# A change to a kernel

A Trainium2 kernel in raw Bass. Each change is traced through the code before it is run; then its result is given, and at the end why.

## The inputs

From the reference program:

~~~python
D_MODEL = 2048
BATCH = 1
SEQ = 256
DEPTH = 1
ATTN_HEADS = 8
HEAD_DIM = 128
ATTN_WIDTH = ATTN_HEADS * HEAD_DIM
CONV_WIDTH = D_MODEL // 2
CONV_K = 3
MOBA_BLOCK = 256
MOBA_TOP_K = 3
QUERY_CHUNK = 64
D_FF = 4 * D_MODEL
PLE_DIM = 256
RMS_EPS = 1e-6
IN_SIZES = (ATTN_WIDTH, ATTN_WIDTH, ATTN_WIDTH, CONV_WIDTH, CONV_WIDTH, CONV_WIDTH, D_MODEL, D_MODEL)
IN_COLS = sum(IN_SIZES)
N_MIXERS = 2
N_META = 16
CONV_WIDTH_2 = 31
HEAD_DIM_2 = 64
N_HEADS = D_MODEL // HEAD_DIM_2
N_KV_HEADS = N_HEADS // 8
GROUP = N_HEADS // N_KV_HEADS
WINDOW = 128
BLOCK = 128
N_BUCKETS = 32
MAX_DISTANCE = 128
D_FF_2 = ((8 * D_MODEL + 3 * 256 - 1) // (3 * 256)) * 256
QKV_WIDTH = (N_HEADS + 2 * N_KV_HEADS) * HEAD_DIM_2
LN_EPS = 1e-5
NEG_INF = -1e30
_drawn_inputs = setup_inputs
def setup_inputs(seed=0):
    out = dict(first_inputs(seed))
    for name, value in second_inputs(seed + 1).items():
        if name != "x":
            out[name + "_2"] = value
    return out
def setup_inputs(seed=0):
    import zlib
    import numpy as np
    out = dict(_drawn_inputs(seed))
    spreads = {}
    factors = {'g_q': 8.0,
     'g_k': 8.0,
     'g_ple': 8.0,
     'conv_b_in_2': 4.461,
     'conv_b_dw_2': 2.784,
     'conv_ln_g_2': 4.317,
     'conv_ln_b_2': 4.998,
     'conv_b_out_2': 3.063,
     'norm_mix_pre_2': 4.579,
     'norm_mix_post_2': 5.173,
     'norm_ffn_pre_2': 4.368,
     'norm_ffn_post_2': 6.367}
    for name, (base, spread) in spreads.items():
        noise = np.random.default_rng([zlib.crc32(name.encode()), seed]).standard_normal(out[name].shape)
        drawn = base * np.exp(spread * noise) if base else spread * noise
        out[name] = jnp.asarray(drawn.astype(out[name].dtype))
    for name, factor in factors.items():
        out[name] = (out[name] * factor).astype(out[name].dtype)
    return out
~~~

## The kernel

This version passes the check below. Parts that the changes do not touch are left out, as marked.

~~~python
from contextlib import ExitStack
import concourse.bass as bass
from concourse import mybir
F32 = mybir.dt.float32
F32R = mybir.dt.float32r
ALU = mybir.AluOpType
ACT = mybir.ActivationFunctionType
AX_X = mybir.AxisListType.X
ds = bass.ds
P = 128
D = 2048
T = 256
KT = D // P
# ... lines 14 to 19 left out
TM = T + META
# ... lines 21 to 25 left out
RING = 4
# ... lines 27 to 32 left out
DVE_TAPS = TAPS2 - PE_TAPS
DVE_LAST = TAPS2 - PE_LAST
# ... lines 35 to 38 left out
XSLOTS = 4
def plan():
# ... lines 41 to 47 left out
    at, hp, unit = {}, 0, 0
    for name, n, per in sizes:
        at[name] = (hp, unit)
# ... lines 51 to 53 left out
def two_block_kernel(nc, io, out):
    at, _, UNITS = plan()
    with ExitStack() as ctx:
        def sb(name, shape, dt=F32, where=ctx):
            return where.enter_context(nc.sbuf_tensor(name, shape, dt))
        def sem(name):
            return ctx.enter_context(nc.semaphore(name))
        r = sb("r", [P, KT, T])
        A = sb("A", [P, KT, 2 * TM], F32R)
# ... lines 63 to 67 left out
        cross = sb("cross", [P, 2, T])
# ... lines 69 to 72 left out
        root = sb("root", [P, 2 * T])
# ... lines 74 to 89 left out
        gp = ctx.enter_context(nc.psum_tensor("gp", [P, 4, 512], F32))
        xp = ctx.enter_context(nc.psum_tensor("xp", [P, 4, 512], F32))
        ones = ones_r[:].bitcast(F32)
        sq_parts = B[:, KT - 2:KT, :]
        def part(M, which, i, n, meta=0):
            a = which * (TM if M is A else T) + meta
            return M[:, i:i + n, a:a + T] if isinstance(i, int) else M[:, ds(i, n), a:a + T]
        def both_parts(M, kt):
            return M[:, kt, :].rearrange("p (a t) -> p a t", a=2)[:, :, 0:T]
        def x_home(c):
            return [xp[:, 2:4, :], gp[:, 2:4, :], xp[:, 0:2, :], xp[:, 2:4, :]][c].rearrange("p a (b t) -> p (a b) t", b=2)
# ... lines 101 to 120 left out
        U = area(KT * LEN2 + KT * T, KT, T)
# ... lines 122 to 125 left out
        tile_squares = [root, cross[:].rearrange("p m t -> p (m t)")]
        v_mean, four_mean_sq = sq[:, T:2 * T], var[:, T:2 * T]
        ln_rstd = xp[:, 3, 0:T]
        rt = work[:, KT * T:KT * T + 2 * D].rearrange("p (a d) -> p a d", a=2)
# ... lines 130 to 137 stand in the diff
            vec[name] = (0, 16 * row)
        vec["b_in"], vec["b_dw"], vec["ln_g"], vec["ln_b"] = (0, 48), (0, 80), (0, 96), (0, 112)
        for row, name in enumerate(["b_out", "mix_pre", "mix_post", "ffn_pre", "ffn_post"]):
            vec[name] = (1, 16 * row)
        vec["g_q"], vec["g_k"], vec["w_conv"] = (1, 80), (1, 81), (1, 82)
        def col(name, i):
            half, c = vec[name]
            return gv[:, half, ds(c + i, 1)]
        loaded = [sem(f"loaded{i}") for i in range(RING)]
        hi_ready, lo_ready, unit_used = sem("hi_ready"), sem("lo_ready"), sem("unit_used")
        cross_out, evacuated = sem("cross_out"), sem("evacuated")
# ... lines 149 to 157 left out
        r_updated, r_hi, r_ready = sem("r_updated"), sem("r_hi"), sem("r_ready")
# ... lines 159 to 182 left out
        mean_ready, ln_normed, ln_silu, ln_hi, ln_ready = (sem("mean_ready"), sem("ln_normed"), sem("ln_silu"),
                                                           sem("ln_hi"), sem("ln_ready"))
        last_sq, gained = sem("last_sq"), sem("gained")
        r_turned, rt_copied, f_turned = sem("r_turned"), sem("rt_copied"), sem("f_turned")
# ... lines 187 to 192 stand in the diff
        def tiles(w):
            return w.rearrange("o (k p) n -> p (o k) n", p=P)
        W = {n: tiles(io[n]) for n in ("w_in", "w_attn_out", "w_conv_out", "w_o", "w_up", "w_down", "w_ple_gate",
                                       "w_ple_proj", "conv_w_in_2", "conv_w_out_2", "ffn_w_gate_2", "ffn_w_up_2",
# ... lines 197 to 199 left out
        def _(sp):
            def load(n, slot, src, first=False):
                if not first:
                    sp.wait_ge(lo_ready, n - RING + 1)
                dst = stage[:, slot, :].rearrange("p (k n) -> p k n", k=src.shape[1])
                sp.dma_start(dst, src).then_inc(loaded[slot], 16)
            def panel(n0, slot0, w, row0, rows, c):
                for u in range(rows // 4):
                    load(n0 + u, (slot0 + u) % RING, w[:, row0 + 4 * u:row0 + 4 * u + 4, ds(c, HPW)])
            def panels(phase, w, its, col0, first_it=0, row0=0):
                n0 = at[phase][1]
# ... lines 211 to 213 left out
            def pairs(phase, wa, ca, wb, cb, its):
                n0 = at[phase][1]
# ... lines 216 to 218 left out
            def half_panels(phase, w):
                n0 = at[phase][1]
# ... lines 221 to 244 left out
            with sp.Fori(0, 4) as rnd:
# ... lines 246 to 249 left out
                with sp.Fori(0, 4) as it:
                    for j in range(2):
                        for u in range(4):
                            load(at["down0"][1] + 64 * rnd + 8 * it + 4 * j + u, u,
                                 W["w_down"][:, ds(rnd * KT + 4 * u, 4), ds(it * (2 * HPW) + j * HPW, HPW)])
            panels("gate", W["w_ple_gate"], 4, 0)
            with sp.Fori(0, 8) as it:
                for j in range(2):
                    for u in range(4):
                        k0 = 8 * (u // 2)
                        load(at["conv2"][1] + 8 * it + 4 * j + u, u,
                             W["conv_w_in_2"][:, k0:k0 + 8, ds((2 * it + j) * P + (u % 2) * D, P)])
            panels("out2", W["conv_w_out_2"], 4, 0)
            for rnd, n in enumerate((8, 8, 6)):
# ... lines 264 to 266 left out
                else:
                    n0 = at["back2"][1]
# ... lines 269 to 275 left out
                if pool_blocks:
                    sp.wait_ge(out_ready, pool_blocks)
                sp.dma_start(out.rearrange("b (a p) d -> p (b a) d", p=P)[:, :, 512 * c:512 * c + 512],
                             ot[:, :, 512 * c:512 * c + 512]).then_inc(stored, 16)
# ... lines 280 to 293 stand in the diff
                        for m in range(2):
                            c = k * HPW + m * P
                            hi, lo = whi[:, slot, c:c + P], wlo[:, slot, c:c + P]
                            bank = gp[:, 2 * j + m, :]
                            nc.tensor.matmul(bank.rearrange("p (a t) -> p a t", a=2), hi, both_parts(M, kt),
                                             start=first, stop=False)
                            done = nc.tensor.matmul(bank[:, T:2 * T], lo, M[:, kt, 0:T], start=False, stop=last)
                    done.then_inc(unit_used, 1)
# ... lines 302 to 319 stand in the diff
            pe.wait_ge(gain_loaded, 16)
            nc.tensor.transpose(xp[:, 1, 0:KT], first_gain, ident[0:KT, 0:KT]).then_inc(vec_turned, 1)
            def turn_x(c):
                pe.wait_ge(x_loaded[c], 16)
                if c == 2:
                    pe.wait_ge(vec_ready, 1)
                if c == 3:
                    pe.wait_ge(h1_ready, 4)
                    pe.wait_ge(evacuated, 1)
# ... lines 329 to 418 left out
            nc.tensor.matmul(xp[:, 1, 0:META], ones, meta_acc, start=True, stop=True).then_inc(meta_sum, 1)
            pe.wait_ge(p_ready, 1)
            hp0, n0 = at["ple"]
            for u in range(4):
                pe.wait_ge(lo_ready, n0 + u + 1)
                for j in range(2):
                    pe.wait_ge(evacuated, XSLOTS + hp0 + 2 * u + j - 1)
# ... lines 426 to 432 left out
                    done.then_inc([ple_half, unit_used][j], 1)
# ... lines 434 to 444 left out
            def conv2(i, j, after=None):
                hp0, n0 = at["conv2"]
                for u in range(4):
                    pe.wait_ge(lo_ready, n0 + 4 * i + u + 1)
                    if u == 0:
                        pe.wait_ge(evacuated, XSLOTS + hp0 + i - 1)
                    o = gp[:, 2 * j + u % 2, 0:TM]
                    for k in range(8):
                        kt = 8 * (u // 2) + k
                        first, last = kt == 0, kt == KT - 1
                        if u % 2 == 0:
                            pe.wait_ge(r_ready, 32 + kt + 1)
# ... lines 457 to 460 left out
                    done.then_inc(unit_used, 1)
                    for f in (after or {}).get(u, ()):
                        f()
            def taps(i, half, free=True):
                def f():
                    pe.wait_ge(evacuated, XSLOTS + at["conv2"][0] + i + 1)
# ... lines 467 to 476 left out
            def sum_for_centre():
                pe.wait_ge(first_added, 1)
                pe.wait_ge(var_ready, 4)
                nc.tensor.matmul(xp[:, 0, 0:T], ones, acc[:, 0:T], start=True, stop=False)
                nc.tensor.matmul(xp[:, 0, 0:T], ones, acc[:, T:2 * T], start=False, stop=True).then_inc(centre_sum, 1)
            conv2(0, 0, {3: [lambda: column_sums(3)]})
# ... lines 483 to 487 left out
            pe.wait_ge(evacuated, XSLOTS + at["conv2"][0] + 16)
# ... lines 489 to 497 left out
            nc.tensor.matmul(xp[:, 0, 0:T], ones, acc[:, 0:T], start=True, stop=False)
            nc.tensor.matmul(xp[:, 2, 0:T], ones, sq[:, 0:T], start=True, stop=False)
            pe.wait_ge(v_ready, 16)
            nc.tensor.matmul(xp[:, 0, 0:T], ones, V[:, KT - 1, :], start=False, stop=True).then_inc(last_sum, 1)
            pe.wait_ge(ln_sq, 9)
            nc.tensor.matmul(xp[:, 2, 0:T], ones, cross[:, 1, :], start=False, stop=True).then_inc(stat_ready, 1)
# ... lines 504 to 510 stand in the diff
                body("back0", it, B, (glu_ready, 0, 2))
            with pe.Fori(0, 8) as it:
                body("glu1", it, A, (r_ready, 48, 4))
            with pe.Fori(0, 4) as it:
                body("back1", it, B, (glu_ready, 8, 2))
            with pe.Fori(0, 6) as it:
                body("glu2", it, A, (r_ready, 48, 4))
# ... lines 518 to 523 left out
            hp0, n0 = at["back2"]
            with pe.Fori(0, 2) as it:
                for j in range(4):
                    step(hp0 + 4 * it + j, j % 2, n0 + 12 * it + 3 * j, B, 0, 3, 3 * j, (glu_ready, 16, 2))
            pe.wait_ge(rt_copied, 1)
            turn_r(1)
            def turn_f(t, c, kt_end):
                for kt in range(4 * c, kt_end):
                    k = kt % 4
                    done = nc.tensor.transpose((gp if t else xp)[:, c, k * P:k * P + P], F[:, kt, t * P:t * P + P], ident[:])
                return done
            pe.wait_ge(evacuated, XSLOTS + hp0 + 8)
            pe.wait_ge(gained, 15)
# ... lines 537 to 539 left out
            for part_of in range(2):
                if part_of:
                    pe.wait_ge(last_sq, 2)
# ... lines 543 to 551 left out
            pe.wait_ge(gained, 16)
# ... lines 553 to 556 left out
        def _(act):
            def take_hi(n, q, slot):
                act.wait_ge(loaded[slot], 16 * q + 16)
                if not isinstance(n, int) or n >= RING:
                    act.wait_ge(unit_used, n - RING + 1)
                nc.scalar.activation(whi[:, slot, :], stage[:, slot, :], ACT.Copy).then_inc(hi_ready, 1)
            def convert(n0, q0, units=4, slot0=0):
                for u in range(units):
                    if not isinstance(n0, int) or n0 + u + RING < UNITS:
                        take_hi(n0 + u + RING, q0 + 1 + (slot0 + u) // RING, (slot0 + u) % RING)
            def take_cross(hp, j, units_done, waited=None, bias=None):
                act.wait_ge(*(waited or (unit_used, units_done)))
                act.wait_ge(evacuated, XSLOTS + hp)
                if bias is None:
                    nc.scalar.activation(cross[:], gp[:, 2 * j:2 * j + 2, T:2 * T], ACT.Copy).then_inc(cross_out, 1)
                else:
                    for m in range(2):
                        last = nc.scalar.activation(cross[:, m, :], gp[:, 2 * j + m, T:2 * T], ACT.Identity, bias=bias(m))
                    last.then_inc(cross_out, 1)
            def body(phase, it, tail, units=None):
                hp0, n0 = at[phase]
                for j in range(2):
                    n = n0 + 8 * it + 4 * j
                    for u in range(4):
                        take_hi(n + RING + u, n0 // RING + 2 * it + j + 1, u)
                        if units and 4 * j + u in units:
                            for f in units[4 * j + u]:
                                f()
                    take_cross(hp0 + 2 * it + j, j, n + 4)
                    tail(it, j)
            def none(it, j):
                pass
            def root_of(k):
                act.wait_ge(inverse_ready, k + 1)
                nc.scalar.activation(root[:, 0:T], root[:, 0:T], ACT.Sqrt).then_inc(root_ready, 1)
            def apply_gain(src, gain, k, h, done):
                if isinstance(h, int) and h == 7:
                    act.wait_ge(last_sq, done)
                else:
                    act.wait_ge(acc_ready, 9 * k + h + 2)
                for m in range(2):
                    t = src[:, ds(2 * h + m, 1), :]
                    last = nc.scalar.activation(t, t, ACT.Copy, scale=col(gain, 2 * h + m))
                last.then_inc(gained, 1)
            def last_squares(src):
                nc.scalar.activation(root[:].rearrange("p (m t) -> p m t", m=2), src[:, KT - 2:KT, :],
                                     ACT.Square).then_inc(last_sq, 1)
            act.dma_start(first_gain, io["g_mix"].rearrange("o (k p) -> (o k) p", p=P)).then_inc(gain_loaded, 16)
            act.wait_ge(vec_turned, 1)
            nc.scalar.activation(gv[:, 0, 0:KT], xp[:, 1, 0:KT], ACT.Copy).then_inc(vec_ready, 1)
            act.wait_ge(vec_ready, 1)
            def hi_of_x(c):
                act.wait_ge(x_turned, c + 1)
                for kk in range(4):
                    nc.scalar.activation(A[:, 4 * c + kk, 0:T], x_home(c)[:, kk, :], ACT.Copy,
                                         scale=col("g_mix", 4 * c + kk)).then_inc(x_hi, 1)
# ... lines 613 to 721 left out
            def hi_of_r(c0, M, gain, hp, meta=0):
                act.wait_ge(r_updated, c0 + hp + 1)
                for m in range(2):
                    nc.scalar.activation(part(M, 0, 2 * hp + m, 1, meta), r[:, ds(2 * hp + m, 1), :], ACT.Copy,
                                         scale=col(gain, 2 * hp + m)).then_inc(r_hi, 1)
# ... lines 727 to 744 left out
            def ffn1(rnd, last):
                hp0, n0 = at["up0"]
                with act.Fori(0, 4) as it:
                    for j in range(2):
# ... lines 749 to 752 left out
                        nc.scalar.activation(part(A, 0, 4 * it + 2 * j, 2), s[:, j, :, 0:T], ACT.Copy).then_inc(up_hi, 1)
# ... lines 754 to 771 left out
            nc.scalar.activation(A[:, :, 0:META], metaT, ACT.Copy).then_inc(meta_hi, 1)
            with act.Fori(1, 4) as it:
                body("gate", it, gate_tail)
            def gates(i):
                act.wait_ge(c2_normed, i + 1)
                nc.scalar.activation(s[:, i % 2, 0, :], gp[:, 2 * (i % 2) + 1, 0:TM], ACT.Sigmoid,
                                     bias=col("b_in", KT + i)).then_inc(c2_sig, 1)
            def diagonals(i):
                if i >= 2:
                    act.wait_ge(pe_tapped, i - 1)
                for a in range(PE_TAPS):
                    nc.scalar.activation(diag[:, PE_TAPS * (i % 2) + a, :], ident[:], ACT.Copy,
                                         scale=taps2[:, i, DVE_TAPS + a:DVE_TAPS + a + 1]).then_inc(diag_ready, 1)
            def last_diagonals(a, b):
                for t in range(a, b):
                    nc.scalar.activation(diag_last[:, t, :], ident[:], ACT.Copy,
                                         scale=taps2[:, KT - 1, DVE_LAST + t:DVE_LAST + t + 1]).then_inc(diag_last_ready, 1)
            def bias_minus_centre(i):
                if i > FIRST_CENTRED:
                    act.wait_ge(tap_done, DVE_TAPS * (i - 1) + 1)
                nc.scalar.activation(minus_centre, centre, ACT.Identity, scale=-1.0, bias=col("b_dw", i)).then_inc(bias_ready, 1)
            def squares_of_v(h):
# ... lines 794 to 799 left out
                nc.scalar.activation(tile_squares[h % 2].rearrange("p (m t) -> p m t", m=2), V[:, 2 * h:2 * h + 2, :],
                                     ACT.Square).then_inc(ln_sq, 1)
            def last_squares_of_v(i):
                act.wait_ge(v_ready, i + 1)
                act.wait_ge(ln_sq_added, 6)
                nc.scalar.activation(cross[:, i - 14, :], V[:, i, :], ACT.Square).then_inc(ln_sq, 1)
# ... lines 806 to 808 left out
            for i in range(16):
# ... lines 810 to 815 left out
                if i == 7:
                    act.wait_ge(centre_sum, 1)
                    nc.scalar.activation(centre, xp[:, 0, 0:T], ACT.Copy, scale=1.0 / (CENTRE_TILES * P)).then_inc(centre_ready, 1)
# ... lines 819 to 838 left out
            for c in range(8):
# ... lines 840 to 842 left out
                for m in range(2):
                    kt = 2 * c + m
                    nc.scalar.activation(xp[:, c % 3, m * T:m * T + T], V[:, kt, :], ACT.Silu, scale=col("ln_g", kt),
                                         bias=col("ln_b", kt)).then_inc(ln_silu, 1)
                act.wait_ge(ln_silu, 2 * c + 2)
                nc.scalar.activation(part(B, 0, 2 * c, 2), xp[:, c % 3, :].rearrange("p (m t) -> p m t", m=2),
                                     ACT.Copy).then_inc(ln_hi, 1)
            hp0, n0 = at["out2"]
            def out2(it, first=False):
                for j in range(2):
                    n = n0 + 8 * it + 4 * j
                    convert(n, n0 // RING + 2 * it + j)
                    take_cross(hp0 + 2 * it + j, j, n + 4, bias=lambda m: col("b_out", 4 * it + 2 * j + m))
# ... lines 856 to 870 stand in the diff
                                         scale=col("ffn_pre", 2 * h + m)).then_inc(post_gained, 1)
# ... lines 872 to 877 stand in the diff
                    if j == 1:
                        c = hp_done + it
                        act.wait_ge(glu_normed, c + 1)
                        nc.scalar.activation(root[:].rearrange("p (m t) -> p m t", m=2), s[:, 0, :, 0:T],
                                             ACT.Sigmoid).then_inc(glu_sig, 1)
                        act.wait_ge(glu_mul, 2 * c + 2)
                        nc.scalar.activation(B[:, ds(2 * it, 2), 0:T], s[:, 0, :, 0:T], ACT.Copy).then_inc(glu_hi, 1)
                body(f"glu{rnd}", it, tail, units)
            squares = {u: [lambda h=h: post_squares(h) for h in (2 * u, 2 * u + 1)] for u in range(4)}
            glu(0, 0, units={**squares, 6: [lambda: root_of(6)]})
# ... lines 888 to 897 left out
            hp0, n0 = at["back2"]
            def copy_r(t):
                act.wait_ge(r_turned, t + 1)
                nc.scalar.activation(rt[:, t, :], xp[:].rearrange("p b f -> p (b f)"), ACT.Copy).then_inc(rt_copied, 1)
            for h in range(8):
                convert(n0 + 3 * h, n0 // RING, 3, 3 * h)
                take_cross(hp0 + h, h % 2, n0 + 3 * h + 3)
                if h == 0:
                    copy_r(0)
                else:
# ... lines 908 to 914 stand in the diff
            nc.scalar.activation(tok[:, 1, :], tok[:, 1, :], ACT.Sqrt).then_inc(token_root, 1)
            act.wait_ge(f_turned, 1)
            act.wait_ge(token_rstd, 1)
            for i, (c, t) in enumerate(OUT_POOL):
                nc.scalar.activation(ot[:, t, 512 * c:512 * c + 512], (gp if t else xp)[:, c, :], ACT.Copy,
                                     scale=tok[:, 3, t:t + 1]).then_inc(scaled, 1)
        @block.vector
        def _(dve):
            def take_lo(n, slot):
                dve.wait_ge(hi_ready, n + 1)
                nc.vector.tensor_tensor(wlo[:, slot, :], stage[:, slot, :], whi[:, slot, :].bitcast(F32),
                                        ALU.subtract).then_inc(lo_ready, 1)
            def convert(n0, units=4, slot0=0):
                for u in range(units):
                    if not isinstance(n0, int) or n0 + u + RING < UNITS:
                        take_lo(n0 + u + RING, (slot0 + u) % RING)
            def add_up(hp, j, dst):
                dve.wait_ge(cross_out, hp + 1 - no_cross[0])
                nc.vector.tensor_tensor(dst, gp[:, 2 * j:2 * j + 2, 0:T], cross[:], ALU.add).then_inc(evacuated, 1)
                dve.wait_ge(evacuated, XSLOTS + hp + 1)
            no_cross = [0]
            def by_rstd(n=2):
                return rstd[:, META:TM].unsqueeze(1).broadcast_to([P, n, T])
            def body(phase, it, tail, units=None):
                hp0, n0 = at[phase]
                for j in range(2):
                    for u in range(4):
                        take_lo(n0 + 8 * it + 4 * j + RING + u, u)
                        if units and 4 * j + u in units:
                            for f in units[4 * j + u]:
                                f()
                    tail(hp0 + 2 * it + j, it, j)
            def variance(k, n, eps):
                dve.wait_ge(stat_ready, n + 1)
                nc.vector.tensor_scalar(var[:, 0:T], xp[:, 0, 0:T], 4.0 / D, 4.0 * eps, ALU.mult, ALU.add).then_inc(var_ready, 1)
                dve.wait_ge(var_ready, k + 1)
                nc.vector.reciprocal(root[:, 0:T], var[:, 0:T]).then_inc(inverse_ready, 1)
# ... lines 952 to 957 left out
                nc.vector.scalar_tensor_tensor(t, t, 3.0, y, ALU.add, ALU.mult).then_inc(rstd_ready, 1)
                dve.wait_ge(rstd_ready, k + 1)
            def lo_of_r(c0, M, gain, hp, meta=0):
                for m in range(2):
                    dve.wait_ge(r_hi, 2 * c0 + 2 * hp + m + 1)
                    nc.vector.scalar_tensor_tensor(part(M, 1, 2 * hp + m, 1, meta), r[:, ds(2 * hp + m, 1), :],
                                                   col(gain, 2 * hp + m), part(M, 0, 2 * hp + m, 1, meta).bitcast(F32),
                                                   ALU.mult, ALU.subtract).then_inc(r_ready, 1)
            dve.wait_ge(vec_ready, 1)
            for c in range(4):
                take_lo(c, c)
                for kk in range(4):
                    kt = 4 * c + kk
                    dve.wait_ge(x_hi, 4 * c + 2 * (kk // 2) + 2)
                    nc.vector.scalar_tensor_tensor(A[:, kt, TM:TM + T], x_home(c)[:, kk, :], col("g_mix", kt),
                                                   A[:, kt, 0:T].bitcast(F32), ALU.mult, ALU.subtract).then_inc(h1_ready, 1)
            def normed_into(dst, ready):
                def tail(hp, it, j):
                    d = dst(it, j)
                    add_up(hp, j, d)
                    nc.vector.tensor_tensor(d, d, by_rstd(), ALU.mult).then_inc(ready, 1)
# ... lines 979 to 981 left out
            def norms(h):
                def variances():
# ... lines 984 to 986 left out
                    nc.vector.tensor_scalar(var[:], xp[:, 0, :], 4.0 / HD, 4.0 * RMS_EPS, ALU.mult, ALU.add).then_inc(qk_var, 1)
                return variances
            def hat(h):
                def hats():
# ... lines 991 to 993 left out
                    for i, g in enumerate(("g_q", "g_k")):
                        nc.vector.scalar_tensor_tensor(qk[:, i:i + 1, :], qkv[:, i, ds(h, 1), :], col(g, 0),
                                                       root[:, i * T:(i + 1) * T].unsqueeze(1), ALU.mult, ALU.mult).then_inc(qk_hat, 1)
                return hats
            def scores(h):
                def maxima():
# ... lines 1000 to 1002 left out
                    nc.vector.tensor_tensor(S[:], xp[:, 1, 0:3 * P], mask[:], ALU.add).then_inc(masked, 1)
# ... lines 1004 to 1135 left out
            def ffn1(rnd, last):
                hp0, n0 = at["up0"]
                with dve.Fori(0, 4) as it:
                    for j in range(2):
# ... lines 1140 to 1147 left out
                        nc.vector.tensor_tensor(part(A, 1, 4 * it + 2 * j, 2), t, part(A, 0, 4 * it + 2 * j, 2).bitcast(F32),
                                                ALU.subtract).then_inc(hidden_ready, 1)
# ... lines 1150 to 1157 left out
            def gate_tail(hp, it, j):
# ... lines 1159 to 1164 left out
                nc.vector.tensor_tensor(rr, rr, t, ALU.add).then_inc(r_updated, 1)
# ... lines 1166 to 1172 left out
            def scaled_pair(i):
                dve.wait_ge(unit_used, n2 + 4 * i + 4)
                g = gp[:, 2 * (i % 2):2 * (i % 2) + 2, 0:TM]
                nc.vector.tensor_tensor(g, g, rstd[:].unsqueeze(1).broadcast_to([P, 2, TM]), ALU.mult).then_inc(c2_normed, 1)
            def gated(i):
                dve.wait_ge(c2_sig, i + 1)
                nc.vector.scalar_tensor_tensor(cin2[:, i, PAD2:LEN2], gp[:, 2 * (i % 2), 0:TM], col("b_in", i),
                                               s[:, i % 2, 0, :], ALU.add, ALU.mult).then_inc(evacuated, 1)
            def taps(i, a, b, bank, n=DVE_TAPS, pe_first=True):
                done = DVE_TAPS * i
                if a == 0:
                    dve.wait_ge(evacuated, XSLOTS + at["conv2"][0] + i + 1)
# ... lines 1185 to 1188 left out
                for t in range(a, b):
# ... lines 1190 to 1192 left out
                    if t == 0 and i < FIRST_CENTRED:
                        nc.vector.tensor_scalar(o, x, w, col("b_dw", i), ALU.mult, ALU.add).then_inc(tap_done, 1)
                    elif t == 0:
                        nc.vector.scalar_tensor_tensor(o, x, w, minus_centre, ALU.mult, ALU.add).then_inc(tap_done, 1)
                    elif t == 1 and not pe_first:
                        nc.vector.tensor_scalar(o, x, w, None, ALU.mult).then_inc(tap_done, 1)
                    else:
                        nc.vector.scalar_tensor_tensor(V[:, i, :] if t == n - 1 else o, x, w, o,
                                                       ALU.mult, ALU.add).then_inc(tap_done, 1)
            def both_sums(i, bank, n, signal):
                dve.wait_ge(tap_done, DVE_TAPS * i + n)
                nc.vector.tensor_tensor(V[:, i, :], bank[:, T:2 * T], V[:, i, :], ALU.add).then_inc(signal, 1)
# ... lines 1205 to 1215 left out
            last = gp[:, 0, :]
            taps(15, 0, DVE_LAST, last, DVE_LAST, pe_first=False)
            both_sums(15, last, DVE_LAST, last_halves)
            dve.wait_ge(last_halves, 1)
            dve.wait_ge(pe_tapped, 16)
            nc.vector.tensor_tensor(V[:, KT - 1, :], xp[:, 3, 0:T], V[:, KT - 1, :], ALU.add).then_inc(v_ready, 1)
# ... lines 1222 to 1227 left out
            v, y = var[:, 0:T], root[:, 0:T]
            nc.vector.scalar_tensor_tensor(v, xp[:, 2, 0:T], 4.0 / D, four_mean_sq, ALU.mult, ALU.add).then_inc(var_ready, 1)
# ... lines 1230 to 1236 left out
            nc.vector.scalar_tensor_tensor(ln_rstd, ln_rstd, 3.0, y, ALU.add, ALU.mult).then_inc(rstd_ready, 1)
            dve.wait_ge(rstd_ready, 5)
            for c in range(8 + 2):
                if c < 8:
                    v = V[:, 2 * c:2 * c + 2, :]
                    dve.wait_ge(mean_taken, c + 1)
                    nc.vector.tensor_tensor(v, v, ln_rstd.unsqueeze(1).broadcast_to([P, 2, T]), ALU.mult).then_inc(ln_normed, 1)
                if c >= 2:
                    h = c - 2
                    dve.wait_ge(ln_hi, h + 1)
                    nc.vector.tensor_tensor(part(B, 1, 2 * h, 2), xp[:, h % 3, :].rearrange("p (m t) -> p m t", m=2),
# ... lines 1248 to 1267 stand in the diff
                    if j == 0 and not (isinstance(it, int) and c == 0):
                        dve.wait_ge(glu_ready, c)
                    add_up(hp, j, s[:, j, :, 0:T])
                    if j == 0:
# ... lines 1272 to 1279 left out
                    nc.vector.tensor_tensor(a, b, root[:].rearrange("p (m t) -> p m t", m=2), ALU.mult).then_inc(glu_mul, 1)
                    dve.wait_ge(glu_hi, c + 1)
                    nc.vector.tensor_tensor(B[:, ds(2 * it, 2), T:2 * T], a, B[:, ds(2 * it, 2), 0:T].bitcast(F32),
                                            ALU.subtract).then_inc(glu_ready, 1)
                body(f"glu{rnd}", it, tail, units)
            def back_tail(first):
                def tail(hp, it, j):
                    f = F[:, ds(4 * it + 2 * j, 2), :]
                    if first:
                        add_up(hp, j, f)
                    else:
                        t = s[:, j, :, 0:T]
                        add_up(hp, j, t)
                        nc.vector.tensor_tensor(f, f, t, ALU.add).then_inc(r_updated, 1)
                return tail
            glu(0, 0, units={6: [lambda: variance(6, 6, RMS_EPS)]})
# ... lines 1296 to 1311 left out
            nc.vector.tensor_reduce(w, gp[:, 3, 0:4].rearrange("p (t a) -> p t a", a=2), AX_X, ALU.add).then_inc(token_var, 1)
            dve.wait_ge(token_var, 1)
            nc.vector.tensor_scalar(v, w, 4.0 / D, 4.0 * RMS_EPS, ALU.mult, ALU.add).then_inc(token_var, 1)
# ... lines 1315 to 1321 left out
            nc.vector.scalar_tensor_tensor(tok[:, 3, :], w, 3.0, y, ALU.add, ALU.mult).then_inc(token_rstd, 1)
# ... lines 1323 to 1325 left out
            for c in range(4):
                for t in range(2):
                    if (c, t) not in OUT_POOL:
                        o = slice(512 * c, 512 * c + 512)
                        nc.vector.scalar_tensor_tensor(ot[:, t, o], (gp if t else xp)[:, c, :], tok[:, 3, t:t + 1], rt[:, t, o],
                                                       ALU.mult, ALU.add).then_inc(added, 1)
        @block.gpsimd
        def _(pool):
# ... lines 1334 to 1343 left out
            for c in (0, 2):
                last = nc.gpsimd.affine_select(out=mask[:, c * P:c * P + P], in_=mask[:, c * P:c * P + P],
                                               compare_op=ALU.is_ge, fill=NEG, base=0, pattern=[[-1, P]],
                                               channel_multiplier=1)
            last.then_inc(consts, 1)
# ... lines 1349 to 1354 left out
            def add_squares(k, h, src, nsq, steps=1):
# ... lines 1356 to 1358 left out
                nc.gpsimd.tensor_tensor(acc[:], acc[:], sq[:], ALU.add).then_inc(acc_ready, steps)
                pool.wait_ge(acc_ready, 9 * k + h + 1 + steps)
            clear(0)
            for h in range(8):
                pool.wait_ge(evacuated, h // 2 + 1)
# ... lines 1364 to 1375 left out
            def refine(h):
# ... lines 1377 to 1383 left out
                nc.gpsimd.tensor_tensor(root[:], root[:], sq[:], ALU.mult).then_inc(qk_rstd, 1)
                pool.wait_ge(qk_rstd, h + 1)
            def values(h):
# ... lines 1387 to 1389 left out
                nc.gpsimd.tensor_copy(vh[:].unsqueeze(1), qkv[:, 2, ds(h, 1), :]).then_inc(vh_ready, 1)
# ... lines 1391 to 1400 left out
            def squares_of_r(k, c0, nsq):
                clear(k)
                with pool.Fori(0, 8) as h:
                    pool.wait_ge(r_updated, c0 + h + 1)
# ... lines 1405 to 1415 left out
            nc.gpsimd.tensor_tensor(mt, three[:].broadcast_to([P, META]), mt, ALU.subtract).then_inc(meta_step, 1)
# ... lines 1417 to 1422 left out
            nc.gpsimd.tensor_tensor(metaT, metaT, my.unsqueeze(1).broadcast_to([P, KT, META]), ALU.mult).then_inc(meta_step, 1)
            squares_of_r(2, 32, 16)
            pool.wait_ge(meta_hi, 1)
            nc.gpsimd.tensor_tensor(A[:, :, TM:TM + META], metaT, A[:, :, 0:META].bitcast(F32), ALU.subtract).then_inc(meta_ready, 1)
# ... lines 1427 to 1429 left out
            def take_lo(n, slot):
                pool.wait_ge(hi_ready, n + 1)
                nc.gpsimd.tensor_tensor(wlo[:, slot, :], stage[:, slot, :], whi[:, slot, :].bitcast(F32),
                                        ALU.subtract).then_inc(lo_ready, 1)
            n0 = at["conv2"][1]
            pool.wait_ge(lo_ready, n0 + RING)
            def add_first():
                pool.wait_ge(v_ready, CENTRE_TILES)
                pool.wait_ge(stat_ready, 4)
                nc.gpsimd.tensor_tensor(two(acc), V[:, 0:2, :], V[:, 2:4, :], ALU.add).then_inc(first_added, 1)
            def take_centre(h):
# ... lines 1441 to 1443 left out
                nc.gpsimd.tensor_tensor(v, v, centre.unsqueeze(1).broadcast_to([P, 2, T]), ALU.subtract).then_inc(centred, 1)
            def add_v(h):
                pool.wait_ge(v_ready, 2 * h + 2)
                v = V[:, 2 * h:2 * h + 2, :]
                if h == 3:
                    pool.wait_ge(centred, 4)
                    nc.gpsimd.tensor_tensor(two(acc), V[:, 4:6, :], v, ALU.add).then_inc(ln_v_added, 1)
                else:
                    pool.wait_ge(ln_v_added, h - 3)
                    nc.gpsimd.tensor_tensor(two(acc), two(acc), v, ALU.add).then_inc(ln_v_added, 1)
            def add_sq(h):
# ... lines 1455 to 1457 left out
                nc.gpsimd.tensor_tensor(sq[:], sq[:], tile_squares[h % 2][:], ALU.add).then_inc(ln_sq_added, 1)
# ... lines 1459 to 1463 left out
            for i in range(16):
                for u in range(RING):
                    take_lo(n0 + RING + 4 * i + u, u)
# ... lines 1467 to 1471 left out
            nc.gpsimd.tensor_tensor(acc[:, 0:T], acc[:, 0:T], acc[:, T:2 * T], ALU.add).then_inc(ln_folded, 1)
            pool.wait_ge(ln_sq_added, 7)
            nc.gpsimd.tensor_tensor(sq[:, 0:T], sq[:, 0:T], sq[:, T:2 * T], ALU.add).then_inc(ln_folded, 1)
            pool.wait_ge(v_ready, 15)
            pool.wait_ge(ln_folded, 2)
            nc.gpsimd.tensor_tensor(acc[:, 0:T], acc[:, 0:T], V[:, KT - 2, :], ALU.add).then_inc(ln_folded, 1)
            pool.wait_ge(ln_sq, 8)
            nc.gpsimd.tensor_tensor(sq[:, 0:T], sq[:, 0:T], cross[:, 0, :], ALU.add).then_inc(ln_folded, 1)
            pool.wait_ge(mean_ready, 1)
            for h in range(8):
                if h == 2:
                    pool.wait_ge(newton, 9)
                v = V[:, 2 * h:2 * h + 2, :]
                nc.gpsimd.tensor_tensor(v, v, v_mean.unsqueeze(1).broadcast_to([P, 2, T]), ALU.subtract).then_inc(mean_taken, 1)
            clear(5)
# ... lines 1487 to 1494 stand in the diff
            for h in range(8):
                pool.wait_ge(post_sq, h + 1)
                pool.wait_ge(acc_ready, 9 * 5 + h + 1)
# ... lines 1498 to 1504 stand in the diff
                pool.wait_ge(scaled, i + 1)
                nc.gpsimd.tensor_tensor(o, o, rt[:, t, 512 * c:512 * c + 512], ALU.add).then_inc(out_ready, 1)
_INS = ["x", "p", "g_mix", "w_in", "g_q", "g_k", "w_conv", "w_attn_out", "w_conv_out", "w_o", "g_mlp", "w_up", "w_down",
        "g_ple", "w_ple_gate", "w_ple_proj", "meta_tokens_2", "conv_w_in_2", "conv_b_in_2", "conv_w_dw_2", "conv_b_dw_2",
# ... lines 1509 to 1525 left out
~~~

## The check

Each version is built for the chip and then run in the instruction-level simulator with its race detector on. The run must end, and the outputs must be finite and agree with the reference within bounds. A version can fail by a data race, a semaphore race, a deadlock, NaN or inf, wrong values, a read of memory that it has not written, or a refusal by the build. The simulator fills memory that was never written with NaN and refuses most reads of bytes that still belong to an earlier tile. The race detector takes semaphore waits and drains, with what follows from them, as order. Queue order serves between TensorE's matmuls and transposes, except in the row-tile case below; on another engine it does not order a compute instruction's write after an earlier compute instruction's read, whatever the distance. It also counts as data races, when nothing orders them, two engines on one PSUM bank and 32-partition quadrant, reads included; two matmuls from different row tiles of one tiling mode into one bank and quadrant; and two Pool instructions in which different Q7 cores both read or both write the same 16 partitions, the cores being counted from each operand's start partition. A wait on an engine's compute instruction covers its earlier compute instructions. Most reads of SBUF or PSUM bytes last written under another tensor's name are refused, padding included.

## Change 1, to the kernel above

~~~diff
--- before.py
+++ after.py
@@ -130,8 +130,9 @@
         ot = work[:, KT * T + 2 * D:KT * T + 4 * D].rearrange("p (a d) -> p a d", a=2)
         table_ahead = work[:, 12800:12803]
         post_rstd = xp[:, 1, 0:T]
+        first_r = [xp[:, 0, 0:T], xp[:, 2, 0:T]]
         def gained_r(h):
-            return xp[:, (0, 2, 3)[h % 3], :].rearrange("p (m t) -> p m t", m=2)
+            return xp[:, (2, 3, 0)[h % 3], :].rearrange("p (m t) -> p m t", m=2)
         tok = small
         vec = {}
         for row, name in enumerate(["g_mix", "g_mlp", "g_ple"]):
@@ -187,6 +188,8 @@
         token_var, token_inverse, token_root, token_newton = sem("token_var"), sem("token_inverse"), sem("token_root"), sem("token_newton")
         token_rstd, scaled, added = sem("token_rstd"), sem("scaled"), sem("added")
         post_normed, post_sq, post_gained = sem("post_normed"), sem("post_sq"), sem("post_gained")
+        first_scaled, first_sum, first_kept = sem("first_scaled"), sem("first_sum"), sem("first_kept")
+        half_crossed, half_added, half_squared = sem("half_crossed"), sem("half_added"), sem("half_squared")
         glu_normed, glu_sig, glu_mul, glu_hi, glu_ready = (sem("glu_normed"), sem("glu_sig"), sem("glu_mul"),
                                                            sem("glu_hi"), sem("glu_ready"))
         out_ready, stored = sem("out_ready"), sem("stored")
@@ -280,14 +283,16 @@
             sp.wait_ge(stored, 64)
         @block.tensor
         def _(pe):
-            def step(hp, j, n0, M, kt0=0, units=4, slot0=0, ready=None, after=None):
+            def step(hp, j, n0, M, kt0=0, units=4, slot0=0, ready=None, after=None, single=False):
                 for u in range(units):
                     slot = (slot0 + u) % RING
                     pe.wait_ge(lo_ready, n0 + u + 1)
                     if u == 0 and not (isinstance(hp, int) and hp == 0):
                         pe.wait_ge(evacuated, XSLOTS + hp - 1)
                     for k in range(4):
-                        if ready and k % 2 == 0:
+                        if single and u == 0 and k < 2:
+                            pe.wait_ge(ready[0], ready[1] + k + 1)
+                        elif ready and k % 2 == 0:
                             pe.wait_ge(ready[0], ready[1] + ready[2] * u + ready[2] // 2 * (k // 2 + 1))
                         kt = kt0 + 4 * u + k
                         first, last = u == 0 and k == 0, u == units - 1 and k == 3
@@ -302,18 +307,19 @@
                     if after and u in after:
                         for f in after[u]:
                             f()
-            def body(phase, it, M, ready, hooks=None, kt0=0):
+            def body(phase, it, M, ready, hooks=None, kt0=0, single=False):
                 hp0, n0 = at[phase]
                 for j in range(2):
                     after = {u - 4 * j: f for u, f in (hooks or {}).items() if u // 4 == j}
-                    step(hp0 + 2 * it + j, j, n0 + 8 * it + 4 * j, M, kt0, ready=ready, after=after)
+                    step(hp0 + 2 * it + j, j, n0 + 8 * it + 4 * j, M, kt0, ready=ready, after=after, single=single and j == 0)
             def column_sums(k, last=0):
                 pe.wait_ge(acc_ready, 9 * (k + 1))
                 nc.tensor.matmul(xp[:, 0, 0:T], ones, acc[:, 0:T], start=True, stop=False)
                 done = nc.tensor.matmul(xp[:, 0, 0:T], ones, acc[:, T:2 * T], start=False, stop=not last)
                 if last:
+                    pe.wait_ge(half_squared, last)
+                    nc.tensor.matmul(xp[:, 0, 0:T], ones, root[:, 0:T], start=False, stop=False)
                     pe.wait_ge(last_sq, last)
-                    nc.tensor.matmul(xp[:, 0, 0:T], ones, root[:, 0:T], start=False, stop=False)
                     done = nc.tensor.matmul(xp[:, 0, 0:T], ones, root[:, T:2 * T], start=False, stop=True)
                 done.then_inc(stat_ready, 1)
             pe.wait_ge(consts, 4)
@@ -504,7 +510,7 @@
             with pe.Fori(0, 4) as it:
                 body("out2", it, B, (ln_ready, 0, 2))
             column_sums(4, 1)
-            body("glu0", 0, A, (r_ready, 48, 4), {5: [lambda: column_sums(5)]})
+            body("glu0", 0, A, (r_ready, 48, 4), {5: [lambda: column_sums(5)]}, single=True)
             with pe.Fori(1, 8) as it:
                 body("glu0", it, A, (r_ready, 48, 4))
             with pe.Fori(0, 4) as it:
@@ -856,15 +862,41 @@
                     if not first or j:
                         apply_gain(U, "mix_post", 4, 2 * it + j - 1, 1)
             out2(0, True)
-            with act.Fori(1, 4) as it:
+            with act.Fori(1, 3) as it:
                 out2(it)
-            act.wait_ge(evacuated, XSLOTS + hp0 + 8)
-            last_squares(U)
-            apply_gain(U, "mix_post", 4, 7, 1)
+            n, q = n0 + 24, n0 // RING + 6
+            convert(n, q)
+            take_cross(hp0 + 6, 0, n + 4, bias=lambda m: col("b_out", 12 + m))
+            apply_gain(U, "mix_post", 4, 5, 1)
+            n, q = n + 4, q + 1
+            take_hi(n + RING, q + 1, 0)
+            take_hi(n + RING + 1, q + 1, 1)
+            apply_gain(U, "mix_post", 4, 6, 1)
+            take_hi(n + RING + 2, q + 1, 2)
+            act.wait_ge(unit_used, n + 4)
+            act.wait_ge(evacuated, XSLOTS + hp0 + 7)
+            for m in range(2):
+                nc.scalar.activation(cross[:, m, :], gp[:, 2 + m, T:2 * T], ACT.Identity,
+                                     bias=col("b_out", 14 + m)).then_inc([half_crossed, cross_out][m], 1)
+            for m in range(2):
+                act.wait_ge(*[(half_added, 1), (evacuated, XSLOTS + hp0 + 8)][m])
+                nc.scalar.activation(root[:, m * T:m * T + T], U[:, KT - 2 + m, :],
+                                     ACT.Square).then_inc([half_squared, last_sq][m], 1)
+            take_hi(n + RING + 3, q + 1, 3)
             root_of(5)
-            for h in range(8):
-                act.wait_ge(r_updated, 48 + h + 1)
-                if h >= 3:
+            for m in range(2):
+                act.wait_ge(first_sum, m + 1)
+                nc.scalar.activation(part(A, 0, m, 1), first_r[m].unsqueeze(1), ACT.Copy, scale=col("ffn_pre", m)).then_inc(r_hi, 1)
+            for h in range(1, 8):
+                if h == 3:
+                    apply_gain(U, "mix_post", 4, 7, 1)
+                    for m in range(2):
+                        nc.scalar.activation(r[:, m, :], first_r[m], ACT.Copy).then_inc(first_kept, 1)
+                act.wait_ge(r_updated, 48 + h)
+                if h == 3:
+                    act.wait_ge(first_kept, 2)
+                    act.wait_ge(r_ready, 48 + 2)
+                if h >= 4:
                     act.wait_ge(r_ready, 48 + 2 * (h - 3) + 2)
                 for m in range(2):
                     nc.scalar.activation(gained_r(h)[:, m, :], r[:, 2 * h + m, :], ACT.Copy,
@@ -872,6 +904,8 @@
                 act.wait_ge(post_gained, 2 * h + 2)
                 nc.scalar.activation(part(A, 0, 2 * h, 2), gained_r(h), ACT.Copy).then_inc(r_hi, 2)
             def post_squares(h):
+                if h == 0:
+                    act.wait_ge(first_kept, 2)
                 nc.scalar.activation(U[:, 2 * h:2 * h + 2, :], r[:, 2 * h:2 * h + 2, :], ACT.Square).then_inc(post_sq, 1)
             def glu(rnd, it, hp_done=0, units=None):
                 def tail(it, j):
@@ -908,7 +942,7 @@
                     apply_gain(F, "ffn_post", 6, h - 1, 2)
             copy_r(1)
             nc.scalar.activation(table_ahead[:, 0:1], ones_r[:, 0:1].bitcast(F32), ACT.Sqrt)
-            act.wait_ge(r_updated, 72)
+            act.wait_ge(r_updated, 71)
             last_squares(F)
             apply_gain(F, "ffn_post", 6, 7, 2)
             act.wait_ge(token_inverse, 1)
@@ -1248,20 +1282,43 @@
                                             part(B, 0, 2 * h, 2).bitcast(F32), ALU.subtract).then_inc(ln_ready, 1)
             dve.wait_ge(lo_ready, at["out2"][1] + RING)
             hp0, n0 = at["out2"]
-            with dve.Fori(0, 4) as it:
+            with dve.Fori(0, 3) as it:
                 for j in range(2):
                     convert(n0 + 8 * it + 4 * j)
                     add_up(hp0 + 2 * it + j, j, U[:, ds(4 * it + 2 * j, 2), :])
+            convert(n0 + 24)
+            add_up(hp0 + 6, 0, U[:, 12:14, :])
+            convert(n0 + 28, 3)
+            for m in range(2):
+                dve.wait_ge(*[(half_crossed, 1), (cross_out, hp0 + 8 - no_cross[0])][m])
+                nc.vector.tensor_tensor(U[:, KT - 2 + m, :], gp[:, 2 + m, 0:T], cross[:, m, :],
+                                        ALU.add).then_inc([half_added, evacuated][m], 1)
             variance(5, 5, RMS_EPS)
-            for h in range(8 + 2):
+            def post_scale(h):
+                u = U[:, 2 * h:2 * h + 2, :]
+                dve.wait_ge(gained, h + 1)
+                nc.vector.tensor_tensor(u, u, post_rstd.unsqueeze(1).broadcast_to([P, 2, T]), ALU.mult).then_inc(post_normed, 1)
+            def post_low(h):
+                dve.wait_ge(r_hi, 48 + 2 * h + 2)
+                nc.vector.tensor_tensor(part(A, 1, 2 * h, 2), gained_r(h), part(A, 0, 2 * h, 2).bitcast(F32),
+                                        ALU.subtract).then_inc(r_ready, 2)
+            def first_low(m):
+                dve.wait_ge(r_hi, 48 + m + 1)
+                nc.vector.scalar_tensor_tensor(part(A, 1, m, 1), first_r[m].unsqueeze(1), col("ffn_pre", m),
+                                               part(A, 0, m, 1).bitcast(F32), ALU.mult, ALU.subtract).then_inc(r_ready, 1)
+            post_scale(1)
+            for m in range(2):
+                nc.vector.tensor_tensor(first_r[m], U[:, m, :], post_rstd, ALU.mult).then_inc(first_scaled, 1)
+                dve.wait_ge(first_scaled, m + 1)
+                nc.vector.tensor_tensor(first_r[m], first_r[m], r[:, m, :], ALU.add).then_inc(first_sum, 1)
+            first_low(0)
+            post_scale(2)
+            first_low(1)
+            for h in range(3, 8 + 2):
                 if h < 8:
-                    u = U[:, 2 * h:2 * h + 2, :]
-                    dve.wait_ge(gained, h + 1)
-                    nc.vector.tensor_tensor(u, u, post_rstd.unsqueeze(1).broadcast_to([P, 2, T]), ALU.mult).then_inc(post_normed, 1)
-                if h >= 2:
-                    dve.wait_ge(r_hi, 48 + 2 * (h - 2) + 2)
-                    nc.vector.tensor_tensor(part(A, 1, 2 * (h - 2), 2), gained_r(h - 2), part(A, 0, 2 * (h - 2), 2).bitcast(F32),
-                                            ALU.subtract).then_inc(r_ready, 2)
+                    post_scale(h)
+                post_low(h - 2)
+            dve.wait_ge(lo_ready, at["glu0"][1] + RING)
             def glu(rnd, it, hp_done=0, units=None):
                 def tail(hp, it, j):
                     c = hp_done + it
@@ -1487,8 +1544,10 @@
             for h in range(7):
                 pool.wait_ge(evacuated, XSLOTS + at["out2"][0] + h + 1)
                 add_squares(4, h, U[:, 2 * h:2 * h + 2, :], 32, 2 if h == 6 else 1)
-            for h in range(8):
-                pool.wait_ge(post_normed, h + 1)
+            pool.wait_ge(lo_ready, at["glu0"][1] + RING - 1)
+            take_lo(at["glu0"][1] + RING - 1, RING - 1)
+            for h in range(1, 8):
+                pool.wait_ge(post_normed, h)
                 o = r[:, 2 * h:2 * h + 2, :]
                 nc.gpsimd.tensor_tensor(o, o, U[:, 2 * h:2 * h + 2, :], ALU.add).then_inc(r_updated, 1)
             clear(6)
@@ -1498,7 +1557,7 @@
                 nc.gpsimd.tensor_tensor(two(acc), two(acc), U[:, 2 * h:2 * h + 2, :], ALU.add).then_inc(acc_ready, 1)
             clear(7)
             for h in range(7):
-                pool.wait_ge(r_updated, 64 + h + 1)
+                pool.wait_ge(r_updated, 63 + h + 1)
                 add_squares(6, h, F[:, 2 * h:2 * h + 2, :], 39, 2 if h == 6 else 1)
             for i, (c, t) in enumerate(OUT_POOL):
                 o = ot[:, t, 512 * c:512 * c + 512]
~~~

### Trace

1. Hunks, in order.
- Names: `first_r` is xp bank 0 and bank 2, columns 0:T; `gained_r` rotates over banks (2, 3, 0) instead of (0, 2, 3).
- Semaphores: six new ones, `first_scaled`, `first_sum`, `first_kept`, `half_crossed`, `half_added`, `half_squared`.
- PE `step`/`body`: `single` splits the first `r_ready` wait in two.
- `column_sums`: the two halves of `root` are waited for separately.
- PE `glu0` trip 0: `single=True`.
- ACT: the last out2 trip is unrolled; squares are made per half; tiles 0 and 1 of r go through `first_r`; the main loop starts at h=1; `first_kept` copies come at h==3; `post_squares(0)` waits for them.
- ACT: `r_updated` 72 becomes 71.
- DVE: out2 is unrolled; `post_scale`, `post_low` and `first_low` replace the loop.
- Pool: takes one `take_lo`; its r loop starts at h=1; the later `r_updated` base goes from 64 to 63.

2. ACT's unrolled out2 trip. The old it=3 gives units n0+24 and n0+28, quotients +6 and +7, and gains 5 and 6. The new text has `n, q = n0 + 24, n0 // RING + 6`, gain 5, then n0+28 with quotient +7, slots 0 and 1, gain 6, slot 2, and slot 3 later. All four slots are still taken once and in increasing order, so `hi_ready` keeps its count.

3. The lo halves. DVE does `convert(n0 + 24)` and then `convert(n0 + 28, 3)`. The fourth is Pool's `take_lo(at["glu0"][1] + RING - 1, RING - 1)`, taking glu0 to follow out2 at n0+32. Pool first waits `lo_ready` for the three before it. Does DVE resume counting too soon? `dve.wait_ge(lo_ready, at["glu0"][1] + RING)` precedes its next conversions. Pool's operands are all in SBUF, as GpSimd requires.

4. Half evacuation. ACT waits `unit_used, n + 4` and `evacuated, XSLOTS + hp0 + 7`, so DVE has read the previous `cross`. It fills `cross[:, 0]` from gp bank 2 and signals `half_crossed`, then `cross[:, 1]` from bank 3 and signals `cross_out`. DVE reads bank 2 after the first signal, while ACT may be on bank 3. These are different banks, so there is no collision. `half_added` 1 and `evacuated` hp0+8 gate the two squares, and PE reads each half of `root` after `half_squared` 1 and `last_sq` 1. The deliberate reorder holds.

5. Could `root` be rewritten under PE's matmul? `variance(5, 5, ...)` waits `stat_ready` 6, attached to the last of those matmuls, before writing `root[:, 0:T]`. Closed there.

6. First tiles on DVE. `post_scale(1)` waits `gained` 2, which also covers gain 0, the earlier ACT work. `first_r[0]` is then written in bank 0, whose sum was read before `var_ready`, and each second op waits `first_scaled` m+1. Each instruction has one PSUM tensor input (`post_rstd` or `first_r[m]`), with U or r in SBUF; the Trainium skill's PSUM page allows one such input on VectorE. Outputs are fp32, so they are legal. ACT waits `first_sum` m+1, writes A and raises `r_hi` to 49 and 50; `first_low(0)` and `first_low(1)` wait for exactly those values and raise `r_ready` to 49 and 50.

7. Bank sharing between engines here. While DVE works on `first_r[1]` in bank 2, ACT reads bank 0; while `first_low(0)` reads bank 0, ACT reads bank 2. `first_low(0)` begins only after ACT has finished tile 0. No same-bank overlap appears.

8. Pool and `r_updated`. `post_scale(1)` gives `post_normed` 1; Pool at h=1 waits 1 and gives `r_updated` 49. ACT's first trip waits `r_updated, 48 + h` = 49. Reached.

9. ACT's main loop, first trip, h=1. Is the count of `post_gained` still in step? The two activations end in `scale=col("ffn_pre", 2 * h + m)).then_inc(post_gained, 1)`, so two increments make it 2. The next line is unchanged: `act.wait_ge(post_gained, 2 * h + 2)`, that is 4. In the old loop h=0 supplied the first two. The replacement for h=0 increments `r_hi` (`.then_inc(r_hi, 1)`), not `post_gained`.

10. Could an unprinted line supply two more? In the previous version the wait at h=0 was for 2, just after two increments; any earlier extra increment would have let ACT read `gained_r(0)` before it was written. Later increments on ACT lie behind this wait. No printed line on another engine increments it. ACT therefore stops with `post_gained` at 2, wanting 4.

11. Consequences of the stop. `r_hi` stays at 50. DVE goes through `post_scale(2)`, `first_low(1)` and `post_scale(3)`, then `post_low(1)` waits `r_hi` 52. Pool finishes h=3 and waits `post_normed` 4. PE in `glu0` passes `r_ready` 49 and 50, then at k=2 waits 48 + 0 + 2·2 = 52. SP's loads wait on `lo_ready`. Every engine is blocked, on every schedule.

12. A second fault lies behind it. `gained_r(h)` gives bank 3 at h=1 and bank 0 at h=2. At h=2 ACT writes `xp[:, 0, 0:T]`, which is `first_r[0]`, while the copy `nc.scalar.activation(r[:, m, :], first_r[m], ...)` runs only at h==3. So `r[:, 0, :]` would receive tile 4's gained values. DVE's own read in `first_low(0)` is safe, since `r_updated` 50 follows `post_scale(2)`, issued after it and covered by the wait. This would be wrong values, but h=2 is never reached.

13. Remaining counts. Total `r_updated` from this phase is 7, so 71 in ACT and base 63 in Pool agree.

14. Ranking. The hang at h=1 is certain and precedes the overwritten bank at h=2; nothing before it shows a race, an illegal operand or an unwritten read. The forecast is a deadlock on `post_gained`.

Verdict before the run: it deadlocks (chance of passing: 3 in 100).

### Result

The version deadlocked.

~~~text
DeadlockException: Deadlock detected!
simulate(): machine quiescent with 26 timeline(s) still parked — deadlock:
  core 0 I-10738: parked on SemWait { wait: SyncWait { sync_type: semaphore, id: 228, ant_name: Some("post_gained"), wait_mode: sem_ge_imm, wait_value: Some(4), wait_reg: None }, receive_overhead_ns: 4 }
  core 0 I-14681: parked on SemWait { wait: SyncWait { sync_type: semaphore, id: 132, ant_name: Some("r_hi"), wait_mode: sem_ge_imm, wait_value: Some(52), wait_reg: None }, receive_overhead_ns: 11 }
  core 0 I-15758: parked on SemWait { wait: SyncWait { sync_type: semaphore, id: 226, ant_name: Some("post_normed"), wait_mode: sem_ge_imm, wait_value: Some(4), wait_reg: None }, receive_overhead_ns: 35 }
  core 0 I-15973: parked on SemWait { wait: SyncWait { sync_type: semaphore, id: 105, ant_name: Some("lo_ready"), wait_mode: sem_ge_reg, wait_value: None, wait_reg: Some("SP_tmp_1142") }, receive_overhead_ns: 0 }
  core 0 I-6734: parked on SemWait { wait: SyncWait { sync_type: semaphore, id: 133, ant_name: Some("r_ready"), wait_mode: sem_ge_imm, wait_value: Some(52), wait_reg: None }, receive_overhead_ns: 29 }
[cut]
~~~

## Trying a fix

Steps 9 and 12. The wait for `post_gained` 4 is ACT's at h=1, with only 2 given; `r_hi` 52, `r_ready` 52 and `post_normed` 4 follow from it. The wait must lose two, and `first_r` be kept before h=2.

~~~diff
--- before.py
+++ after.py
@@ -889,12 +889,13 @@
                 nc.scalar.activation(part(A, 0, m, 1), first_r[m].unsqueeze(1), ACT.Copy, scale=col("ffn_pre", m)).then_inc(r_hi, 1)
             for h in range(1, 8):
+                if h == 2:
+                    act.wait_ge(r_ready, 48 + 2)
+                    for m in range(2):
+                        nc.scalar.activation(r[:, m, :], first_r[m], ACT.Copy).then_inc(first_kept, 1)
                 if h == 3:
                     apply_gain(U, "mix_post", 4, 7, 1)
-                    for m in range(2):
-                        nc.scalar.activation(r[:, m, :], first_r[m], ACT.Copy).then_inc(first_kept, 1)
                 act.wait_ge(r_updated, 48 + h)
-                if h == 3:
+                if h == 2:
                     act.wait_ge(first_kept, 2)
-                    act.wait_ge(r_ready, 48 + 2)
                 if h >= 4:
                     act.wait_ge(r_ready, 48 + 2 * (h - 3) + 2)
@@ -902,5 +903,5 @@
                     nc.scalar.activation(gained_r(h)[:, m, :], r[:, 2 * h + m, :], ACT.Copy,
                                          scale=col("ffn_pre", 2 * h + m)).then_inc(post_gained, 1)
-                act.wait_ge(post_gained, 2 * h + 2)
+                act.wait_ge(post_gained, 2 * h)
                 nc.scalar.activation(part(A, 0, 2 * h, 2), gained_r(h), ACT.Copy).then_inc(r_hi, 2)
             def post_squares(h):
~~~

Two increments per trip from h=1 make `2 * h` exact. Copies at h=2 precede the write of bank 0, and `first_kept` 2 orders it. Waiting `r_ready` 50 before them keeps ACT off bank 2 while `first_low(1)` reads it, which the copies at h=3 did not ensure; DVE reaches 50 without needing ACT's h=2. The remaining risk is a left-out line that still counts eight `r_updated` or `post_normed` increments. Chance of passing: 82 in 100.

The patched version passed the check.

The check passed, so no left-out line broke the patched version; it was not run on a chip. The patch cures the hang. The moved copies and the `r_ready` 50 wait were tested only together with it. They give up deferring the copies past h=2, and bank 0's copy waits for 50 though `first_low(0)` is done at 49.

## Why change 1 failed

A wait may ask only for increments that can be issued, on any engine, without that wait having passed first. With the trip for h=0 peeled off, trip h has 2h of `post_gained` behind it. In the original kernel the loop began at h=0, and its first trip supplied the missing two.

Two further faults lie later in the code than the hang and did not cause it; each breaks a rule of its own. A rotated bank must not be written before the last read of what it holds: step 12 names bank 0 at h=2. And two engines may not read one PSUM bank and quadrant unordered: at h==3 ACT's copy from bank 2 would have been ordered after `post_scale(2)` through `r_updated` 50, but not after `first_low(1)`.

That the wait for `post_gained` 4 cannot be met follows from the code's own counts. A chip would hang too: the Trainium skill's page on debugging hangs lists unsatisfiable semaphore waits as a cause.

The trace in hindsight. The forecast of a deadlock was right. Steps 9 and 10 decided it, and step 11's values for `r_hi`, `post_normed` and `r_ready` match the message. Step 10 argued past left-out lines from the earlier h=0 wait; the result bears it out.

Step 12's overwrite was never reached in the failing run. Step 7 looked at bank sharing only around the first tiles, and no step took up ACT's later copy from bank 2 beside `first_low(1)`. The patched version has neither fault by its code: the copies stand at h==2 behind `r_ready` 50, and `first_kept` 2 is waited for before `gained_r(2)` is written.

To carry over. When a trip is taken out of a loop and no longer raises a semaphore that it used to raise, recount every wait on that semaphore, in the remaining trips and after the loop, on every engine. Recheck too which trip first reuses each rotated buffer, and which engine may still be reading it.
